# A change to a kernel

A Trainium2 kernel in Tile. Each change is traced through the code before it is run; then its result is given, and at the end why.

## The inputs

From the reference program:

~~~python
D_MODEL = 1024
BATCH = 1
SEQ = 256
DEPTH = 2
EPS = 1e-6
GLA_HEADS = 4
GLA_DK = 128
GLA_DV = 256
GLA_GATE_RANK = 16
GLA_GATE_TAU = 16.0
GLA_CHUNK = 64
GLA_PROJ = GLA_HEADS * (2 * GLA_DK + 2 * GLA_DV) + GLA_GATE_RANK
SWA_HEADS = 16
SWA_KV_HEADS = 4
SWA_GROUP = SWA_HEADS // SWA_KV_HEADS
SWA_HEAD_DIM = 64
SWA_WINDOW = 128
SWA_BLOCK = 128
ROT_DIM = SWA_HEAD_DIM // 4
ROPE_THETA = 500000.0
PEER_HEADS = 8
PEER_N_KEYS = 128
PEER_EXPERTS = PEER_N_KEYS * PEER_N_KEYS
PEER_TOPK = 16
PEER_QDIM = 256
PEER_BLOCK = 128
DEPTH_2 = 1
RET_HEADS = 4
RET_DK = 256
RET_DV = 256
RET_CHUNK = 128
MLA_HEADS = 8
MLA_NOPE = 128
MLA_ROPE = 64
MLA_V = 128
MLA_Q_LORA = 384
MLA_KV_LORA = 256
ATTN_BLOCK = 128
ROPE_THETA_2 = 10000.0
N_GROUPS = 4
EXPERTS_PER_GROUP = 8
TOP_K = 2
D_EXPERT = 256
RET_QK_W = RET_HEADS * RET_DK
RET_V_W = RET_HEADS * RET_DV
MLA_V_W = MLA_HEADS * MLA_V
IN_W = sum(SPLITS)
_drawn_inputs = setup_inputs
def setup_inputs(seed=0):
    out = dict(first_inputs(seed))
    for name, value in second_inputs(seed + 1).items():
        if name != "x":
            out[name + "_2"] = value
    return out
def setup_inputs(seed=0):
    import zlib
    import numpy as np
    out = dict(_drawn_inputs(seed))
    spreads = {}
    factors = {'norm_g': 3.077,
     'gla_b_g2': 3.75,
     'gla_norm_g': 5.56,
     'kv_mod_b': 4.792,
     'kv_norm_g': 8.0,
     'swa_sinks': 6.986,
     'norm1_2': 7.397,
     'norm2_2': 4.484,
     'q_norm_2': 8.0,
     'kv_norm_2': 8.0,
     'b_grp_2': 8.0,
     'b_exp_2': 6.089,
     'final_norm_2': 2.844}
    for name, (base, spread) in spreads.items():
        noise = np.random.default_rng([zlib.crc32(name.encode()), seed]).standard_normal(out[name].shape)
        drawn = base * np.exp(spread * noise) if base else spread * noise
        out[name] = __import__('jax').numpy.asarray(drawn.astype(out[name].dtype))
    for name, factor in factors.items():
        out[name] = (out[name] * factor).astype(out[name].dtype)
    return out
~~~

## The kernel

This version passes the check below. Parts that the changes do not touch are left out, as marked.

~~~python
import itertools
import math
from contextlib import ExitStack
import numpy as np
import concourse.bass as bass
import concourse.tile as tile
from concourse import mybir
from concourse._compat import with_exitstack
F32 = mybir.dt.float32
F32R = mybir.dt.float32r
I32 = mybir.dt.int32
U32 = mybir.dt.uint32
AFTER = mybir.DependencyInfo(mybir.DependencyClass.Sync, mybir.DependencyReason.DATA)
AF = mybir.ActivationFunctionType
OP = mybir.AluOpType
# ... lines 16 to 22 left out
STAIR_OFF = [sum(STAIR[:i]) for i in range(16)]
NCAND = sum(STAIR)
# ... lines 25 to 129 left out
class Prog:
    def __init__(self, ctx, tc, A, pages):
        self.ctx, self.tc, self.A, self.nc = ctx, tc, A, tc.nc
        nc = self.nc
        self.cp = ctx.enter_context(tc.tile_pool(name="cp", bufs=1))
# ... lines 135 to 148 left out
        self.ss, self.ss1 = [[None, None] for _ in range(2)], [[None, None] for _ in range(2)]
# ... lines 150 to 157 left out
        self.X = self.x8()
# ... lines 159 to 173 left out
    def temps(self, pool, bufs=4, width=1024):
# ... lines 175 to 179 left out
    def x8(self, dt=F32):
        return self.cp.tile([128, 2, D], dt, name="X", tag="X", bufs=1)
# ... lines 182 to 187 left out
    def fill(self, ahead):
        nc = self.nc
        while self.split_at < min(self.taken + ahead + 1, len(self.pages)):
            for src in self.pages[self.split_at + len(self.landed):self.split_at + 1 + self.early]:
                r = self.raw()[:, :src.shape[-1]]
                nc.sync.dma_start(r, src)
                self.landed.append(r)
            self.split_at += 1
            r = self.landed.pop(0)
# ... lines 197 to 205 left out
            self.ready.append((hi[:, :n], lo[:, :n]))
    def page(self, ahead=2):
        self.fill(ahead)
        self.taken += 1
        return self.ready.pop(0)
# ... lines 211 to 215 left out
    def proj_nat(self, act, K, N, outs, done=None):
        nn = (N + 511) // 512
        w = N // nn
        for o in outs:
            o.extend(self.bank("acc") for _ in range(nn))
        held = []
        for k in range(K):
            held.append(self.page(2 if done is None or k < K - 1 else 1))
            if done is not None and k == K - 2:
                continue
            for tb in range(2):
                t = slice(tb * 128, tb * 128 + 128)
                for n in range(nn):
                    c = slice(n * w, n * w + w)
# ... lines 230 to 232 left out
                    if done is not None and k == K - 1:
# ... lines 234 to 236 left out
    def proj_T(self, act, K, nchunk, outs, done=None, col=None):
        outs.extend(self.bank("acc") for _ in range((nchunk + 1) // 2))
        col = col or (lambda i: slice(i * 128, i * 128 + 128))
        held = []
        for k in range(K):
            held.append(self.page(2 if k < K - 1 else 1))
            if k == K - 2:
                continue
            for i in range(nchunk):
# ... lines 246 to 251 left out
                if k == K - 1 and done is not None and i % 2:
# ... lines 253 to 267 left out
    def work(self, n):
        for _ in range(n):
# ... lines 270 to 272 left out
    def drive(self, main, side=None):
        for _ in main:
            if side is not None:
# ... lines 276 to 301 left out
    def sums(self, tb, n, ss=None, src=None):
        if ss is None:
            ss = self.cp.tile([128, 1], F32, name="ss", tag="ss", bufs=12)
        self.ss[tb][n] = ss
        src = self.X[:, tb, n * 512:n * 512 + 512] if src is None else src
        self.nc.scalar.activation(self.tmp()[:, :512], src, AF.Square, accum_out=ss)
    def rows(self, tb, eng=None):
        e = eng or self.nc.vector
        for n in range(2):
            if self.ss[tb][n] is None:
# ... lines 312 to 335 left out
    def turned(self, tags=("tp", "tp", "tp", "gv")):
        nc = self.nc
        banks = [self.bank(t) for t in tags]
        for tb in range(2):
            if self.dg[tb] is None:
# ... lines 341 to 348 left out
    def affine(self, i, banks, a, sh, hi, lo, nch=8):
        nc = self.nc
        t = self.tmp()
        at = lambda x, j, k: x[:, (2 * j + k) * 256:(2 * j + k) * 256 + 256]
        def aff(j, k):
            c, o, b = 2 * (i + j) + k, at(t, j, k), banks[j][:, k * 256:k * 256 + 256]
            if j and sh is None:
# ... lines 356 to 358 left out
            elif sh is None:
# ... lines 360 to 373 left out
    def modulate(self, name, hi, lo, gain=None, banks=None):
        if gain is not None:
# ... lines 376 to 384 left out
    def gemv(self, cidx, w, h, ns, done):
        nc = self.nc
        acc = self.acc
        ps = self.bank("gv") if acc is None else None
# ... lines 389 to 393 left out
        for c in range(8):
# ... lines 395 to 397 left out
            if acc is None:
# ... lines 399 to 404 left out
        if acc is not None:
# ... lines 406 to 410 left out
        if acc is None:
            yield
            yield
    def mods(self, *names):
        nc, A = self.nc, self.A
        for nm in names:
# ... lines 417 to 422 left out
            ns = 2 if ng is None else 4
            m = None if ng is None else self.cp.tile([128, 2, 8], F32, name="mc_" + nm)
            for h in {"c": (0,), "d": (1,)}.get(nm[0], (0, 1)):
                def done(ps):
# ... lines 427 to 431 left out
                    if ng is None:
# ... lines 433 to 439 left out
                    cs = slice(4 * h, 4 * h + 4)
# ... lines 441 to 469 left out
    def residual(self, G, banks, tb, n, ss=None, turn=True):
        nc = self.nc
        c = slice(n * 512, n * 512 + 512)
# ... lines 473 to 477 left out
        if self.gnext is not None:
# ... lines 479 to 482 left out
        if turn and tb:
            self.diag(n, self.gnext is not None)
    def gla(self):
        nc, A, tc = self.nc, self.A, self.tc
        with tc.tile_pool(name="gp", bufs=1) as gp:
# ... lines 488 to 491 left out
            for _ in range(5):
# ... lines 493 to 499 left out
            for _ in range(4):
# ... lines 501 to 504 left out
            def start():
# ... lines 506 to 510 left out
                for _ in a0:
# ... lines 512 to 522 left out
            def gates():
# ... lines 524 to 566 left out
            def aside():
                yield from start()
                yield from gates()
# ... lines 570 to 586 left out
            def scores():
# ... lines 588 to 599 left out
                for h in range(4):
                    nc.tensor.transpose(pk[:, h * 128:h * 128 + 128], kk[:, h], self.ident)
                nc.scalar.copy(kn.rearrange("p a b -> p (a b)"), pk)
                yield
                for tb in range(2):
                    t = slice(tb * 128, tb * 128 + 128)
                    p1, p2 = self.bank("tp"), self.bank("tp")
                    for h in range(4):
                        nc.tensor.matmul(p1[:, h * 128:h * 128 + 128], lhsT=kt[:, h, t], rhs=qt[:, h, t],
                                         start=True, stop=True)
                        nc.tensor.matmul(p2[:64, h * 128:h * 128 + 128], lhsT=kd[:, h, tb * 128:tb * 128 + 64],
                                         rhs=qt[:, h, t], start=True, stop=True)
                    p1v = p1.rearrange("p (h c) -> p h c", h=4)
                    p2v = p2.rearrange("p (h c) -> p h c", h=4)
                    nc.vector.copy_predicated(sT[:, tb], tri[:, None, :].bitcast(I32).to_broadcast([128, 4, 128]), p1v)
                    nc.vector.tensor_copy(sT[:64, tb, :, 64:], p2v[:64, :, 64:])
                    yield
            def mixing():
                for i in range(2):
                    p = self.bank("tp")
                    for h in range(2):
                        nc.tensor.matmul(p[:, h * 256:h * 256 + 256], lhsT=kn[:, 2 * i + h], rhs=v[:, 0, 2 * i + h],
                                         start=True, stop=True)
                    nc.scalar.copy(st[:, 2 * i:2 * i + 2].rearrange("p a b -> p (a b)"), p)
                    yield
                for tb in range(2):
                    ps = []
                    for i in range(2):
                        p = self.bank("tp")
                        ps.append(p)
                        for hh in range(2):
                            h = 2 * i + hh
                            q = p[:, hh * 256:hh * 256 + 256]
                            nc.tensor.matmul(q, lhsT=sT[:, tb, h], rhs=v[:, tb, h], start=True, stop=tb == 0)
                            if tb:
                                nc.tensor.matmul(q, lhsT=qq[:, h], rhs=st[:, h], start=False, stop=True)
                            nc.scalar.activation(self.tmp()[:, :256], q, AF.Square,
                                                 accum_out=gss[:, tb * 4 + h:tb * 4 + h + 1])
                    r = self.rstd(gss[:, tb * 4:tb * 4 + 4], 256, 4)
                    for h in range(4):
                        nc.vector.tensor_scalar(o[:, tb, h], ps[h // 2][:, (h % 2) * 256:(h % 2) * 256 + 256],
                                                r[:, h:h + 1], None, op0=OP.mult)
                    yield
                    yield
            pv = [[], []]
            self.drive(self.proj_nat(act, 8, 1024, pv, lambda tb, n: nc.scalar.copy(
                v[:, tb, 2 * n:2 * n + 2].rearrange("p a b -> p (a b)"), pv[tb][n])), side)
            pv = [[], []]
            def gate(tb, n):
                if tb == n == 0:
                    for _ in side:
                        pass
                t = self.tmp()[:, :512]
                nc.scalar.activation(t, pv[tb][n], AF.Silu)
                d = o[:, tb, 2 * n:2 * n + 2].rearrange("p a b -> p (a b)")
                nc.vector.tensor_tensor(d, d, t, OP.mult)
            self.drive(self.proj_nat(act, 8, 1024, pv, gate), side)
            oh, ol = big("oh", F32R), big("ol", F32R)
            banks = []
            self.transpose_to(lambda tb: o[:, tb].rearrange("p a b -> p (a b)"),
                              lambda c0, n, b: banks.append(b.rearrange("p k t -> p (k t)")), tag="tp4")
            for i in (0, 2):
                self.affine(i, banks[i:i + 2], lambda c: self.glan[:, c % 2:c % 2 + 1], None, oh, ol)
            self.need("c0")
            G = self.gbcast("c0", gp.tile([128, 1024], F32, name="G"))
            y = [[], []]
            self.drive(self.proj_nat((oh, ol), 8, 1024, y, lambda tb, n: self.residual(G, y, tb, n)))
            for _ in self.zq:
                pass
            self.need("b0")
            self.acc, self.graw, self.bg, self.rate = None, self.raw, self.later, 0
    def peer(self, l, mcname, rate=0.0, due=(), fuse=False):
        nc, A, tc = self.nc, self.A, self.tc
        with tc.tile_pool(name=f"ap{l}", bufs=1) as ap:
            W = ap.tile([128, 128, 256], F32, name="A")
            flat = W.rearrange("p a b -> p (a b)")
            turn_ = [0]
            def tmp():
                i = turn_[0] = (turn_[0] + 1) % 8
                return flat[:, (16 + 4 * i) * 256:(20 + 4 * i) * 256]
# ... lines 680 to 687 stand in the diff
            xd = self.dp.tile([128, 2, D], F32, name="xd")
            nc.sync.dma_start(xd, self.X)
            self.rate, self.due = 0, due
            qT = W[:, 74:90, :]
            subk = W[:, 73].rearrange("p (s n) -> p s n", s=2)
            nc.sync.dma_start(subk, A["subk"][:, l])
            S0 = flat[:, 90 * 256:106 * 256].rearrange("p (b h s n) -> p b h s n", b=2, h=8, s=2)
            for g in range(2):
                bk = []
                self.drive(self.proj_T((xh, xl), 8, 8, bk, lambda i: nc.scalar.copy(
                    qT[:, g * 8 + 2 * i:g * 8 + 2 * i + 2], bk[i].rearrange("p (a b) -> p a b", a=2))), rest)
            def topk():
                for tb in range(2):
                    for hp in range(4):
                        b = self.bank("tp")
                        for j in range(4):
                            nc.tensor.matmul(b[:, j * 128:j * 128 + 128],
                                             lhsT=qT[:, hp * 4 + j, tb * 128:tb * 128 + 128],
                                             rhs=subk[:, j % 2], start=True, stop=True)
                        nc.scalar.copy(S0[:, tb, 2 * hp:2 * hp + 2].rearrange("p h s n -> p (h s n)"), b)
                        yield 0.1
                base = 106 * 256
                pos = [base]
                def take(*shape, dt=F32):
                    n = int(np.prod(shape))
                    v = flat[:, pos[0]:pos[0] + n]
                    pos[0] += n
                    if dt != F32:
                        v = v.bitcast(dt)
                    if len(shape) == 2:
                        v = v.rearrange("p (a b) -> p a b", a=shape[0])
                    elif len(shape) == 3:
                        v = v.rearrange("p (a b c) -> p a b c", a=shape[0], b=shape[1])
                    return v
                V, I, If = take(2, 8, 16), take(2, 8, 16, dt=U32), take(2, 8, 16)
                cand, E = take(8, NCAND), take(8, NCAND)
                CV, CI, CIf = take(8, 16), take(8, 16, dt=U32), take(8, 16)
                oh, Ev = take(3, 16, NCAND), take(8, 16)
                i1, i2, g = take(8, 16), take(8, 16), take(8, 16)
                sm, s2 = take(8), take(2, 128)
                nc.vector.tensor_tensor(s2[:, 0], self.ident, self.iota, OP.mult)
                nc.vector.tensor_reduce(tok, s2[:, 0], axis=AX.X, op=OP.add)
                def top16(src, tmp, v, i):
                    nc.vector.max(v[:, 0:8], src)
                    nc.vector.max_index(i[:, 0:8], v[:, 0:8], src)
                    nc.vector.match_replace(tmp, v[:, 0:8], src, -3.0e38)
                    nc.vector.max(v[:, 8:16], tmp)
                    nc.vector.max_index(i[:, 8:16], v[:, 8:16], tmp)
                def best(h):
                    for k in (h, h + 1):
                        top16(cand[:, k], s2[:, 0, :NCAND], CV[:, k], CI[:, k])
                        yield 1.3
                    nc.vector.tensor_copy(CIf[:, h:h + 2], CI[:, h:h + 2])
                    yield 0.9
                def numbers(h):
                    for k in (h, h + 1):
                        x = oh[:, k % 3]
                        nc.vector.tensor_tensor(x, self.iota[:, None, :NCAND].to_broadcast([128, 16, NCAND]),
                                                CIf[:, k, :, None].to_broadcast([128, 16, NCAND]), OP.is_equal)
                        yield 1.0
                        nc.vector.tensor_tensor(x, x, E[:, k:k + 1, :].to_broadcast([128, 16, NCAND]), OP.mult)
                        yield 1.0
                def total(h):
                    for k in (h, h + 1):
                        nc.vector.tensor_reduce(Ev[:, k], oh[:, k % 3], axis=AX.X, op=OP.add)
                        yield 1.0
                for tb in range(2):
                    for h in range(8):
                        for s in range(2):
                            top16(S0[:, tb, h, s], s2[:, s], V[:, s, h], I[:, s, h])
                            yield 1.7
                    nc.vector.tensor_copy(If, I)
                    nc.vector.tensor_scalar(If[:, 0], If[:, 0], 128.0, None, op0=OP.mult)
                    yield 1.5
                    for i in range(9):
                        n, o = STAIR[i], STAIR_OFF[i]
                        if i < 8:
                            sl = slice(o, o + n)
                            for dst, src in ((cand, V), (E, If)):
                                nc.vector.tensor_tensor(dst[:, :, sl], src[:, 1, :, 0:n],
                                                        src[:, 0, :, i:i + 1].to_broadcast([128, 8, n]), OP.add)
                        else:
                            for dst, src in ((cand, V), (E, If)):
                                nc.vector.tensor_tensor(dst[:, :, o:o + 8], src[:, 0, :, 8:16],
                                                        src[:, 1, :, 0:1].to_broadcast([128, 8, 8]), OP.add)
                        yield 0.4
                    w = g if tb else gate
                    for h in range(0, 8, 2):
                        yield from best(h)
                        yield from numbers(h)
                        yield from total(h)
                        p = slice(h, h + 2)
                        nc.vector.tensor_tensor(w[:, p], CV[:, p], CV[:, p, 0:1].to_broadcast([128, 2, 16]),
                                                OP.subtract)
                        nc.scalar.activation(w[:, p], w[:, p], AF.Exp)
                        if tb:
                            continue
                        nc.vector.scalar_tensor_tensor(row[:, p], Ev[:, p], 128.0,
                                                       tok[:, 0:1, None].to_broadcast([128, 2, 16]),
                                                       op0=OP.mult, op1=OP.add)
                        yield 0.2
                        nc.vector.tensor_reduce(sm[:, p], w[:, p], axis=AX.X, op=OP.add)
                        nc.vector.reciprocal(sm[:, p], sm[:, p])
                        nc.vector.tensor_tensor(w[:, p], w[:, p], sm[:, p, None].to_broadcast([128, 2, 16]), OP.mult)
                        todo.extend((k, j) for k in (h, h + 1) for j in range(16))
                        yield 0.3
                    if tb == 0:
                        continue
                    nc.vector.tensor_scalar(i1, Ev, 1.0 / 128, -127.0 / 256, op0=OP.mult, op1=OP.add)
                    nc.vector.tensor_scalar(i1, i1, 12582912.0, -12582912.0, op0=OP.add, op1=OP.add)
                    nc.vector.scalar_tensor_tensor(i2, i1, -128.0, Ev, op0=OP.mult, op1=OP.add)
                    nc.vector.tensor_reduce(sm, g, axis=AX.X, op=OP.add)
                    nc.vector.reciprocal(sm, sm)
                    nc.vector.tensor_tensor(g, g, sm[:, :, None].to_broadcast([128, 8, 16]), OP.mult)
                    yield 7.0
                    b = self.bank("tp")
                    for j, src in enumerate((i1, i2, g)):
                        nc.tensor.transpose(b[:, j * 128:j * 128 + 128], src.rearrange("p a b -> p (a b)"), self.ident)
                    nc.scalar.copy(IT, b[:, :384].rearrange("p (a b) -> p a b", a=3))
            todo, sent = [], {}
            def scatter(h, j):
                nc.gpsimd.nop()
                d = nc.gpsimd.indirect_dma_start(
                    out=gtab, out_offset=bass.IndirectOffsetOnAxis(ap=row[:, h, j:j + 1], axis=0),
                    in_=gate[:, h, j:j + 1], in_offset=None, compute_op=OP.add).ins
                for k, ds in sent.items():
                    for q in ds:
                        if j == 0 and k == h - 1:
                            tc.add_manual_dep(d, q.name, AFTER, reason="the same rows")
                        else:
                            tc.declare_no_dep(d, q, reason="one head, or behind a head's first")
                sent.setdefault(h, []).append(d)
            tk = topk()
            credit = 0.0
            NG, I0 = 32, 90
            gx = None
# ... lines 824 to 843 stand in the diff
                ob = onehot(q)
                for j in range(2):
                    t = 2 * q + j
                    nc.scalar.activation(ob[:, 1, j], self.iota, AF.Abs, scale=-1.0, bias=IT[:, 1, t:t + 1])
                    nc.vector.tensor_scalar(ob[:, 0, j], self.iota, IT[:, 0, t:t + 1], IT[:, 2, t:t + 1],
                                            op0=OP.is_equal, op1=OP.mult)
                nc.scalar.activation(ob[:, 1], ob[:, 1], AF.Relu, scale=-1.0, bias=1.0)
            def gmul(q4, m):
                b = self.bank("tp")
                bv = b.rearrange("p (j e) -> p j e", j=4)
                for j in range(4):
                    ob = onehot(2 * q4 + j // 2)
                    nc.tensor.matmul(bv[:, j], lhsT=ob[:, 1, j % 2], rhs=ob[:, 0, j % 2], start=True, stop=True)
                    if j % 2 and 2 * q4 + j // 2 + 4 < 64:
                        ghot(2 * q4 + j // 2 + 4)
                ts = slice(128 + 4 * q4, 132 + 4 * q4)
                be = bv.rearrange("p j e -> p e j")
                if m < 128:
                    nc.scalar.copy(W[:, m:, ts], be[:, m:])
                nc.vector.tensor_tensor(W[:, :m, ts], W[:, :m, ts], be[:, :m], OP.mult)
            def wsplit(g):
                t = self.act8() if g else self.x8(F32R).rearrange("p b (a t) -> p (b a) t", t=256)
                hi, lo = t[:, :4], t[:, 4:]
                self.split(W[:, 4 * g:4 * g + 4], hi, lo)
                return hi, lo
            nq = 0
            self.nlo = 0
            for i in range(128):
# ... lines 872 to 880 stand in the diff
                    credit += 1.6 if todo or sent else 2.1
                elif i == I0 - 2:
                    assert sum(tk) == 0
                    gx = self.x8().rearrange("p a b -> p (a b)")
                    for q in range(4):
                        ghot(q)
                o = self.bank("acc")[:, :256]
                for c in range(8):
                    self.mm3(o, hi[:, c], lo[:, c], xh[:, c], xl[:, c], c == 0, c == 7)
                tq = 4 * nq
                nc.scalar.activation(W[:, i, :(128 if tq else 256)], o[:, :(128 if tq else 256)], AF.Gelu)
                if tq:
                    tmp = gt[:, i % 2]
                    nc.scalar.activation(tmp[:, :tq], o[:, 128:128 + tq], AF.Gelu)
                    nc.vector.tensor_tensor(W[:, i, 128:128 + tq], W[:, i, 128:128 + tq], tmp[:, :tq], OP.mult)
                if 0 < tq < 128:
                    nc.scalar.activation(W[:, i, 128 + tq:], o[:, 128 + tq:], AF.Gelu)
                if i >= I0:
                    want = min(NG, -(-NG * (i - I0 + 1) // (126 - I0)))
# ... lines 900 to 908 stand in the diff
            def vmm(i, tb, w, p):
                t = slice(tb * 128, tb * 128 + 128)
                for n in range(2):
                    c = slice(n * 512, n * 512 + 512)
                    self.mm3(acc[tb][n], w[0][:, i % 4, t], w[1][:, i % 4, t], p[0][:, c], p[1][:, c], i == 0, i == 127)
            held = []
            for i in range(128):
                if i % 4 == 0:
                    w = pw
# ... lines 918 to 926 stand in the diff
                if i == 60:
                    self.need(f"d{l}")
                    G = self.gbcast(f"d{l}", flat[:, 48 * 256:52 * 256])
                if i == 118:
                    self.need(*self.due)
                    self.rate = 0
                    self.X = self.x8()
                    nc.sync.dma_start(self.X, xd)
                    if fuse:
                        self.gnext = flat[:, 52 * 256:56 * 256]
                        nc.sync.dma_start(self.gnext, bass.AP(tensor=A["fng"].tensor, offset=A["fng"].offset,
                                                              ap=[[0, 128], [1, D]]))
                held.append((i, p))
                if i == 126:
                    continue
                for tb in range(2):
                    t = slice(tb * 128, tb * 128 + 128)
                    for n in range(2):
                        c = slice(n * 512, n * 512 + 512)
                        for k, (hi, lo) in held:
                            self.mm3(acc[tb][n], w[0][:, k % 4, t], w[1][:, k % 4, t], hi[:, c], lo[:, c],
                                     k == 0, k == 127)
                        if i == 127:
                            self.residual(G, acc, tb, n)
                held = []
                self.tick()
            self.acc, self.gnext, self.graw = None, None, self.raw
    def rope_tab(self, pool):
        nc, A = self.nc, self.A
        inv8 = pool.tile([128, 8], F32, name="inv8")
        nc.sync.dma_start(inv8, A["cst"][:, 768:776])
        pi = pool.tile([128, 2], I32, name="pi")
        nc.sync.dma_start(pi, A["pos"], allow_slow_non_contiguous=True)
        pf = pool.tile([128, 2], F32, name="pf")
        nc.vector.tensor_copy(pf, pi)
        t = pool.tile([128, 4, 2, 8], F32, name="ang")
        r, k, co, si = (t[:, i] for i in range(4))
        nc.vector.tensor_tensor(r, pf[:, :, None].to_broadcast([128, 2, 8]),
                                inv8[:, None, :].to_broadcast([128, 2, 8]), OP.mult)
        tp = 2 * math.pi
        nc.vector.tensor_scalar(k, r, 1.0 / tp, 12582912.0, op0=OP.mult, op1=OP.add)
        nc.vector.tensor_scalar(k, k, -12582912.0, None, op0=OP.add)
        c1 = 6.28125
        c2 = float(np.float32(np.round((tp - c1) * 2.0 ** 22) / 2.0 ** 22))
        c3 = float(np.float32(tp - c1 - c2))
        for c in (c1, c2, c3):
            nc.vector.scalar_tensor_tensor(r, k, -c, r, op0=OP.mult, op1=OP.add)
        nc.vector.tensor_scalar(r, r, math.pi, -math.pi, op0=OP.min, op1=OP.max)
        nc.scalar.activation(si, r, AF.Sin)
        nc.scalar.activation(co, r, AF.Abs)
        nc.vector.tensor_scalar(co, co, -1.0, math.pi / 2, op0=OP.mult, op1=OP.add)
        nc.scalar.activation(co, co, AF.Sin)
        return co, si
    def rope8(self, x, nh, co, si, pool, tag):
        nc = self.nc
        t = pool.tile([128, 4, nh, 8], F32, name="rope8", tag=tag, bufs=2)
        a, b = x[:, :, 0:8], x[:, :, 8:16]
        c, s = (v[:, None, :].to_broadcast([128, nh, 8]) for v in (co, si))
        tt = nc.vector.tensor_tensor
        tt(t[:, 0], a, c, OP.mult)
        tt(t[:, 1], b, s, OP.mult)
        tt(t[:, 2], b, c, OP.mult)
        tt(t[:, 3], a, s, OP.mult)
        tt(a, t[:, 0], t[:, 1], OP.subtract)
        tt(b, t[:, 2], t[:, 3], OP.add)
    def pipeline(self, n, stages, side=False):
        depth = max(s for s, _ in stages)
        for step in range(n + depth):
            for s, f in stages:
                if 0 <= step - s < n:
                    f(step - s)
            yield
    def swa(self, due=()):
        nc, A, tc = self.nc, self.A, self.tc
        self.need("kv", "a1")
        with tc.tile_pool(name="sp", bufs=1) as sp:
            self.temps(sp, 4)
            hi, lo = self.act8(), self.act8()
            h2, l2 = (sp.tile([128, 8, 256], F32R, name=n) for n in ("h2", "l2"))
            banks = self.turned()
# ... lines 1007 to 1062 left out
            def scores(i):
                d = it[i]
                nb, g = d["nb"], d["g"]
                nk, t, h4 = 1 + nb, slice(nb * 128, nb * 128 + 128), slice(4 * g, 4 * g + 4)
                m, neg = mx[:, nb, 0], mx[:, nb, 1]
                s = d["s"] = sp.tile([128, 4, 256], F32, name="s", tag="s", bufs=4)
                for z in range(2):
# ... lines 1070 to 1074 left out
                    for kb in range(nk):
                        mask = caus if kb == nb else prev
                        ks = slice(kb * 128, kb * 128 + 128)
# ... lines 1078 to 1083 left out
            def exps(i):
                d = it[i]
                nb, g, s = d["nb"], d["g"], d["s"]
                nk, h4 = 1 + nb, slice(4 * g, 4 * g + 4)
# ... lines 1088 to 1094 left out
            def norms(i):
                d = it[i]
                nb, g, s = d["nb"], d["g"], d["s"]
                nk, h4 = 1 + nb, slice(4 * g, 4 * g + 4)
# ... lines 1099 to 1105 left out
            def turns(i):
                d = it[i]
                d["P"] = []
                for kb in range(1 + d["nb"]):
# ... lines 1110 to 1116 left out
                    d["P"].append(P)
            def values(i):
                d = it[i]
                nb, g = d["nb"], d["g"]
                po = d["po"] = self.bank("acc")
                for kb in range(1 + nb):
                    for z in range(2):
                        nc.tensor.matmul(po[64 * z:64 * z + 64, :256], lhsT=v[:, kb, g],
                                         rhs=d["P"][kb][:, z * 256:z * 256 + 256], start=kb == 0, stop=kb == nb)
            def evac(i):
                d = it[i]
                nb, g = d["nb"], d["g"]
                t = slice(nb * 128, nb * 128 + 128)
# ... lines 1130 to 1132 left out
            for _ in self.pipeline(8, [(4, evac), (3, turns), (0, scores), (1, exps), (1, norms), (3, values)]):
# ... lines 1134 to 1138 left out
            for _ in self.zq:
                pass
            self.acc, self.graw = None, self.raw
    def final(self, i, out):
        nc, A, tc = self.nc, self.A, self.tc
        with tc.tile_pool(name=f"fp{i}", bufs=1) as fp:
# ... lines 1145 to 1147 left out
            for tb in range(2):
# ... lines 1149 to 1151 left out
                for n in range(2):
                    x = self.X[:, tb, n * 512:n * 512 + 512]
                    nc.vector.scalar_tensor_tensor(x, x, r, g[:, n * 512:n * 512 + 512], op0=OP.mult, op1=OP.mult)
                    if out is not None:
                        nc.sync.dma_start(out[tb][:, n * 512:n * 512 + 512], x)
    def mix(self, due=(), fuse=False):
        nc, A, tc = self.nc, self.A, self.tc
        tt = nc.vector.tensor_tensor
        with tc.tile_pool(name="mo", bufs=1) as mo:
# ... lines 1161 to 1165 left out
            g2 = [big("g0"), big("g1")]
# ... lines 1167 to 1172 left out
            def ahead():
                for n in (1, 1, 1, 1, 1, 1, 1, 1, 1, 1, 1, 1, 1, 1):
                    for _ in range(n):
# ... lines 1176 to 1178 left out
                for n in (2, 2, 3, 3, 6):
                    for _ in range(n):
# ... lines 1181 to 1201 left out
    def branches(self, mi, big, act, oh, ol, gate, due, fuse, rest):
# ... lines 1203 to 1206 left out
        most, wide = (x.rearrange("p a b -> p (a b)") for x in gate)
# ... lines 1208 to 1243 left out
        def latents():
# ... lines 1245 to 1259 left out
            self.transpose_to(lambda tb: cs[:, tb], lambda c0, n, b: banks.append(b.rearrange("p k t -> p (k t)")), 5)
# ... lines 1261 to 1288 left out
        def queries():
            for g in range(2):
                bk, pq = [self.bank("acc") for _ in range(2)], self.bank("acc")
                for k in range(3):
# ... lines 1293 to 1296 left out
                    for tb in range(2):
                        t = slice(tb * 128, tb * 128 + 128)
# ... lines 1299 to 1306 left out
        def keys():
            for g in range(2):
                bk, pv = [self.bank("acc") for _ in range(2)], [self.bank("acc") for _ in range(2)]
                for k in range(2):
# ... lines 1311 to 1315 left out
                    for tb in range(2):
                        t = slice(tb * 128, tb * 128 + 128)
# ... lines 1318 to 1333 left out
        def scores(i):
            d = it[i]
            nb, hp = d["nb"], d["hp"]
            nk, t, h2 = 1 + nb, slice(nb * 128, nb * 128 + 128), slice(2 * hp, 2 * hp + 2)
# ... lines 1338 to 1345 left out
            for kb in range(nk):
                ks = slice(kb * 128, kb * 128 + 128)
# ... lines 1348 to 1355 left out
        def exps(i):
# ... lines 1357 to 1363 left out
            h2 = slice(2 * hp, 2 * hp + 2)
# ... lines 1365 to 1378 left out
        def values(i):
            d = it[i]
            nk = 1 + d["nb"]
            po = d["po"] = self.bank("tp")
            for j in range(2):
                for kb in range(nk):
                    nc.tensor.matmul(po[:, j * 128:j * 128 + 128], lhsT=v[:, kb, 2 * d["hp"] + j], rhs=d["P"][:, j, kb],
                                     start=kb == 0, stop=kb == nk - 1)
        def evac(i):
            d = it[i]
            t, h2 = slice(d["nb"] * 128, d["nb"] * 128 + 128), slice(2 * d["hp"], 2 * d["hp"] + 2)
            self.evac_split(d["po"][:, :256].rearrange("p (c t) -> p c t", c=2), oh[:, h2, t], ol[:, h2, t])
        attn = self.pipeline(8, [(3, evac), (2, turns), (0, scores), (1, exps), (2, values)])
# ... lines 1392 to 1398 left out
        for _ in attn:
# ... lines 1400 to 1408 left out
        def retention():
            def decayed(nb, h):
                t = slice(nb * 128, nb * 128 + 128)
# ... lines 1412 to 1452 left out
        for w in range(2):
            bk = []
            self.drive(self.proj_T(act, 8, 8, bk, lambda i: nc.scalar.activation(
                gate[w][:, 2 * i:2 * i + 2], bk[i].rearrange("p (a b) -> p a b", a=2), AF.Sigmoid)), ret)
        for _ in ret:
# ... lines 1458 to 1460 left out
    def expert_page(self):
        g, k, h = self.elist.pop(0)
# ... lines 1463 to 1478 left out
        self.eready.append(t.rearrange("p (j n) -> p j n", j=2))
    def expert(self):
        while len(self.eready) < len(ERING) and self.elist:
            self.expert_page()
        p = [self.eready.pop(0) for _ in range(2)]
# ... lines 1484 to 1500 left out
    def route(self, mp, xT, rs, then):
# ... lines 1502 to 1504 left out
        gate = mp.tile([128, 2, 4, 8], F32, name="gate")
# ... lines 1506 to 1518 left out
        ix = mp.tile([128, 2, 2, 8], U32, name="rti")
        ixf = mp.tile([128, 2, 2, 8], F32, name="rtif")
        iota = self.iota[:, :8]
        def one(tb):
# ... lines 1523 to 1568 left out
            tt(gate[:, tb], oh[:, :4, None].to_broadcast([128, 4, 8]), b[:, None, :].to_broadcast([128, 4, 8]), OP.mult)
        for _ in itertools.zip_longest(one(0), one(1)):
            pass
        return [x.rearrange("p b g e -> p b (g e)") for x in (gate, mask)]
    def moe(self):
        nc, A, tc = self.nc, self.A, self.tc
        tt = nc.vector.tensor_tensor
        if self.rt is None:
            self.ep = {t: self.right(t) for t in ("ew", "ez")}
            self.rt = self.right("rt")
            for _ in self.router():
                pass
        with tc.tile_pool(name="ep", bufs=1) as mp:
# ... lines 1582 to 1591 left out
            for tb in range(2):
# ... lines 1593 to 1602 left out
                rs.append(r)
            for tb in range(2):
                xn.append(mp.tile([128, 1024], F32, name=f"xn{tb}"))
                nc.scalar.activation(xn[tb], self.X[:, tb], AF.Copy, scale=rs[tb])
            acc = [[self.bank("acc") for _ in range(2)] for _ in range(2)]
# ... lines 1608 to 1610 left out
            gate, mask = self.route(mp, xT, rs, lambda: [carry(0, n) for n in range(2)])
# ... lines 1612 to 1620 left out
            def prep(g):
                es = slice(4 * g, 4 * g + 4)
# ... lines 1623 to 1625 left out
                tt(P[:, 1], P[:, 0], gate[:, :, es, None].to_broadcast([128, 2, 4, 32]), OP.mult)
                Pv = P.rearrange("p w b e s -> p w b (e s)")
                xg = mp.tile([128, 8, 128], F32, name="xg", tag="xg", bufs=1)
                for h in range(2):
                    b = self.bank("tp")
                    for k in range(4):
                        c = slice((4 * h + k) * 128, (4 * h + k) * 128 + 128)
# ... lines 1633 to 1649 left out
            def hidden(xg):
                b = self.bank("gv")
                for k in range(8):
                    w = self.expert()
                    for j in range(4):
                        s = slice(32 * j, 32 * j + 32)
# ... lines 1656 to 1660 left out
            def output(g, hd, PT, acc, done):
# ... lines 1662 to 1675 left out
                for n in range(2):
                    c = slice(n * 512, n * 512 + 512)
                    for k in range(2):
                        for j in range(4):
                            s = slice(32 * j, 32 * j + 32)
# ... lines 1681 to 1686 left out
            def done(tb, n):
                x, p = self.X[:, tb, n * 512:n * 512 + 512], acc[tb][n]
                if self.out is None:
# ... lines 1690 to 1725 left out
            if self.out is None:
# ... lines 1727 to 1738 left out
def program(ctx, tc, A, out, stages=STAGES):
# ... lines 1740 to 1742 left out
    early = {"gla": (), "peer0": ("b0",), "swa": ("kv", "a1", "c1"), "peer1": ("b1",), "mix": ("a2", "c2"),
             "moe": ("b2", "d2")}.get(stages[0], ())
# ... lines 1745 to 1747 left out
    with tc.tile_pool(name="first", bufs=1) as pool:
        P.temps(pool, 2)
        for _ in P.mods(*early):
# ... lines 1751 to 1803 left out
~~~

## The check

Each version is built for the chip and then run in the instruction-level simulator with its race detector on. The run must end, and the outputs must be finite and agree with the reference within bounds. A version can fail by a data race, a semaphore race, a deadlock, NaN or inf, wrong values, a read of memory that it has not written, or a refusal by the build. The simulator fills memory that was never written with NaN and refuses most reads of bytes that still belong to an earlier tile. Tile gives a tile its slot at its first write; tiles of one tag take their slots in the order in which the code first writes them, while other ready work may be reordered; a deadlock over slots is found when the kernel is built.

## Change 1, to the kernel above

~~~diff
--- before.py
+++ after.py
@@ -680,8 +680,9 @@
             self.tmp = tmp
             xh, xl = self.act8(), self.act8()
             rest = self.modulate(mcname, xh, xl)
-            row = ap.tile([128, 8, 16], U32, name="row")
-            gate = ap.tile([128, 8, 16], F32, name="gate")
+            rg = ap.tile([128, 2, 128], F32, name="rg")
+            row, gate = (rg[:, i].rearrange("p (a b) -> p a b", a=8) for i in range(2))
+            row = row.bitcast(U32)
             tok = ap.tile([128, 1], F32, name="tok")
             gtab = self.gd[l]
             IT = ap.tile([128, 3, 128], F32, name="IT")
@@ -824,20 +825,30 @@
             gt = ap.tile([128, 2, 128], F32, name="gt")
             g0 = ap.tile([128, 2, 128], F32, name="g0")
             gview = gtab.rearrange("(g a p t) o -> g p a (t o)", a=4, p=128, t=128)
-            gring = []
-            def gated(g):
-                w = W[:, 4 * g:4 * g + 4, :128]
-                if g == 3:
-                    x = self.x8().rearrange("p b (a t) -> p (b a) t", t=128)
-                    gring.extend(x[:, 4 * k:4 * k + 4] for k in range(4))
-                for k in range(2 if g < 3 else 1):
-                    n = slice(2 * k, 2 * k + 2) if g < 3 else slice(0, 4)
-                    t = g0 if g < 3 else gring[g % 4]
-                    d = nc.gpsimd.dma_start(t, gview[g][:, n]).ins
-                    if g == k == 0:
-                        for q in sum(sent.values(), []):
-                            tc.add_manual_dep(d, q.name, AFTER, reason="gates")
-                    nc.vector.tensor_tensor(w[:, n], w[:, n], t, OP.mult)
+            slots = {}
+            def gload(g, k=None, slot=None):
+                if k is None:
+                    if g == 3:
+                        slots["x"] = self.x8().rearrange("p b (a t) -> p (b a) t", t=128)
+                    n, t = slice(0, 4), slots["x"][:, g % 4 * 4:g % 4 * 4 + 4]
+                else:
+                    n, t = slice(2 * k, 2 * k + 2), slot
+                d = nc.sync.dma_start(t, gview[g][:, n]).ins
+                if g == k == 0:
+                    for q in sum(sent.values(), []):
+                        tc.add_manual_dep(d, q.name, AFTER, reason="gates")
+                slots[g, k] = W[:, 4 * g + n.start:4 * g + n.stop, :128], t
+            def gmult(g, k=None):
+                w, t = slots.pop((g, k))
+                nc.vector.tensor_tensor(w, w, t, OP.mult)
+            uplan = {121: [(gload, 0, 0, g0)], 122: [(gload, 0, 1, rg)], 124: [(gmult, 0, 0)],
+                     125: [(gmult, 0, 1), (gload, 1, 0, g0)], 126: [(gload, 1, 1, rg)]}
+            vplan = {0: [(gmult, 1, 0), (gmult, 1, 1), (gload, 2, 0, g0), (gload, 2, 1, rg)],
+                     3: [(gmult, 2, 0), (gmult, 2, 1)], 4: [(gload, 3)], 5: [(gload, 4)]}
+            for g in range(5, 32):
+                vplan.setdefault(4 * g - 13, []).append((gload, g))
+            for g in range(3, 32):
+                vplan.setdefault(max(8, 4 * g - 7), []).append((gmult, g))
             def onehot(q):
                 return gx[:, q % 4 * 512:q % 4 * 512 + 512].rearrange("p (s j e) -> p s j e", s=2, j=2)
             def ghot(q):
@@ -872,9 +883,7 @@
                 self.lo_every = 0 if todo or sent else 2
                 hi, lo = (x.rearrange("p (c e) -> p c e", c=8) for x in self.page())
                 if i == 127:
-                    gated(0)
                     pw = wsplit(0)
-                    gated(1)
                 if i < I0 - 2:
                     while credit > 0:
                         credit -= next(tk, 1000.0)
@@ -900,9 +909,11 @@
                     while nq < want:
                         gmul(nq, i + 1)
                         nq += 1
-                for _ in range(2 if i < 120 else 128):
+                for _ in range(2 if i < 118 else 128):
                     if todo:
                         scatter(*todo.pop(0))
+                for f, *x in uplan.get(i, ()):
+                    f(*x)
             assert len(sum(sent.values(), [])) == 128 and nq == NG
             self.lo_every = 2
             acc = [[self.bank("acc") for _ in range(2)] for _ in range(2)]
@@ -918,9 +929,8 @@
                 p = self.page(2 if i < 127 else 1)
                 if i % 4 == 1 and i + 3 < 128:
                     pw = wsplit(i // 4 + 1)
-                if i % 4 == 2 and i < 115:
-                    for g in [(2,), (3,), (4, 5)][i // 4] if i < 12 else (i // 4 + 3,):
-                        gated(g)
+                for f, *x in vplan.get(i, ()):
+                    f(*x)
                 if i == 24:
                     ring = itertools.cycle([flat[:, k * 256:k * 256 + 1024] for k in (8, 12, 16, 20)])
                     self.acc, self.graw, self.rate = flat[:, :1024], lambda: next(ring), rate
~~~

### Trace

1. Hunks in order.
   - Hunk 1: `row` and `gate` become two halves of one F32 tile `rg` [128,2,128], with `row` bitcast to U32.
   - Hunk 2: `gated` splits into `gload` (DMA, now on `nc.sync`) and `gmult` (VectorE), driven by `uplan` and `vplan`. Buffers are `g0`, `rg` and an `x8` tile (tag X, bufs=1).
   - Hunk 3: at i == 127 only `wsplit(0)` stays.
   - Hunk 4: the scatter drain starts at 118 instead of 120, and `uplan` runs after it.
   - Hunk 5: `vplan` replaces the `i % 4 == 2` calls.

2. Shapes of `rg`. `rg[:, i]` is [128,128]; the rearrange with a=8 gives [128,8,16], as both old tiles had. 8*16*4 = 512 bytes each, so `rg` is 1024 bytes and the total does not grow. Is the U32 view legal as a scatter offset? `row[:, h, j:j+1]` is still a [128,1] U32 access. The kernel bitcasts views elsewhere, both in `take` (U32 outputs of `max_index`) and in `tri[:, None, :].bitcast(I32)`. The write `scalar_tensor_tensor(row[:, p], ...)` goes through the same U32 view, so conversion to integer happens as before. Whether `IndirectOffsetOnAxis` looks past the view's dtype is not printed; a small remainder stays there.

3. Who still needs `row` or `gate` when `rg` is overwritten? Writes to them happen only for tb == 0 (`w = g if tb else gate`, and `if tb: continue` before `row`). `assert sum(tk) == 0` at i = 88 shows topk is finished by then. The remaining readers are the 128 scatters. `todo` gets its entries inside topk, so nothing is added after 88. From i = 118 the `range(128)` loop would empty whatever is left of it. `gload(0, 1, rg)` is traced at i = 122, so all 128 readers precede it in the code, and the write-after-read edges run from each scatter to that DMA. The data cannot be overwritten under a scatter.

4. Are the gtab reads ordered behind the scatters? At 121, `gload(0, 0, g0)` sees `sent` complete and takes `tc.add_manual_dep(d, q.name, AFTER, ...)` for all 128. `gload(0, 1, rg)` has no manual edge, and two DMAs on one queue are not ordered in completion by the Trainium skill's DMA page. Could it read gtab early? Its destination `rg` was read by every scatter (row word and gate word), so its issue waits for their full completion anyway. That closes it without relying on queue order.

5. The later loads.
   - `gload(1, 0, g0)` at 125 rewrites `g0` behind `gmult(0, 0)` at 124, which itself waited for load (0,0).
   - `gload(1, 1, rg)` at 126 is behind `gmult(0, 1)` at 125.
   - The group 2 loads at v-loop 0 are listed after both group 1 multiplies in the same list.
   - Group 3 and up write the x8 slot, which is free only after the matmuls on `wsplit(0)`. `wsplit(0)` itself reads W rows 0 to 3 after `gmult(0, *)`, hence after the first loads.
   
   Every gtab read therefore lies behind the scatters by waits, even if the scheduler moves ready work.

6. Is each group multiplied before it is split? `wsplit(g)` runs at i = 4g-3 for g >= 1.
   - Group 0: multiplies at 124 and 125, split at 127.
   - Group 1: multiplies at v 0, split at v 1.
   - Group 2: multiplies at 3, split at 5.
   - Group 3: max(8,5) = 8, split at 9.
   - Group 4: max(8,9) = 9, split at 13. Iteration 9 does `wsplit(3)` first, which is another group.
   - Group 17: 61, split at 65.
   - Group 31: 117, split at 121.
   
   All 32 groups are covered once: 0 in `uplan`, 1 and 2 in the literal `vplan`, 3 to 31 in the second loop. The Gelu writes of rows 4g..4g+3 come from i <= 127 of the first loop. Group 1 rows are long done, and group 31's rows 124..127 are written before v 0.

7. Dictionary and plan keys. Loads for g >= 5 are at 4g-13 = 7, 11, ..., 111; multiplies are at 8, 9, 13, ..., 117. `gload(3)` is at 4 and `gload(4)` at 5, so `slots["x"]` exists before group 4. Each pop follows its load: (3) 4 then 8, (4) 5 then 9, (5) 7 then 13, (6) 11 then 17. `gload(g)` stores the key (g, None) and `gmult(g)` pops (g, None). `g == k == 0` is false for k None. No iteration number in the plan is skipped: the `continue` at 126 comes after the plan line.

8. Ring slots in the x8 tile. [128,2,1024] with t=128 gives 16 rows, so four slots of four rows. Slot 3 is loaded at 4, multiplied at 8, and reloaded for group 7 at 15. In general reload at 4g-13 follows `gmult(g-4)` at 4g-23. Group 31 finishes at 117, and `self.X = self.x8()` comes at 118, so the ring is not read after the next X tile.

9. The earlier claim of tag X. The ring was first written at i = 6; now at i = 4. Does anything still read `wsplit(0)` then? `if i % 4 == 0: w = pw` switches to `wsplit(1)` (an act8 tile) at the start of 4. `held` is emptied after each trip except 126, so the matmuls of i = 3 are the last readers of the old tile. The tag order stays gx, wsplit(0), ring, X. gx ends with nq = 32: at i = 125 want = ceil(32*36/36) = 32, before 127.

10. Could the new waits on the sync queue close a cycle with the pages? The DMA at 121 holds page loads behind it until the scatters finish. The scatters need `rg`, the zeroed table and each other, none of which comes from a later page. `gload(3)` waits for the matmuls of i = 3; their page loads were issued by `fill` in earlier trips, and page 4's `fill` precedes it. The g0/rg reloads wait on multiplies whose inputs are earlier loads. Every edge points back in the code, so no ring forms.

11. Operands. gview[g][:, n] is [128,2,128] for k = 0, 1 and [128,4,128] otherwise, matching `g0`, `rg` and the ring slot. It is an F32 to F32 plain copy, which needs no cast or accumulate, so the sync queue may carry it. W slices use `4 * g + n.start`, right for both halves. The multiply has both SBUF inputs starting at partition 0, so no quadrant difference arises.

12. Regions of W reused later. At i = 24 the raw ring takes rows 8 to 23; group 5 was split at 17. Rows 0 to 3 were split at 127. G at 60 takes rows 48 to 51, group 12, split at 45. At 118 rows 52 to 55, group 13, were split at 49. No late `gmult` touches them, since group g is multiplied before its split.

13. The drain change from 120 to 118. `lo_every` depends on `todo or sent`, and `sent` stays non-empty once the first scatter is traced, so the paging is unchanged. `assert len(...) == 128` holds.

14. Weighing. No fault was met. The riskiest new access is the DMA of group 0's second half into `rg`, over the scatter offsets and gates; it is closed by tracing all scatters by i = 118 at the latest and by each scatter reading `rg`. A small doubt remains over the bitcast view as an indirect offset. The forecast is that this version passes.

Verdict before the run: it passes the check (chance of passing: 88 in 100).

### Result

The version passed the check.

## Why change 1 passed

A near version deadlocked:

~~~text
DeadlockException: Deadlock detected!
Tile X_10150 (needed by I-10151, InstDMACopy from kernel.py::944) is waiting for a slot of tag 'X' (without tag= or offset=, a tile's tag is its name) of pool 'cp' (bufs=1); all of that tag's slots are held by X_7791.
If the tiles on a line above must be live at the same time, raise bufs= for their tag or give some of them another tag.
  line 1810, in kernel: with tile.TileContext(nc) as tc:
~~~

From that version to this one:

~~~diff
--- before.py
+++ after.py
@@ -847,7 +847,7 @@
                      3: [(gmult, 2, 0), (gmult, 2, 1)], 4: [(gload, 3)], 5: [(gload, 4)]}
             for g in range(5, 32):
-                vplan.setdefault(4 * g - 11, []).append((gload, g))
+                vplan.setdefault(4 * g - 13, []).append((gload, g))
             for g in range(3, 32):
-                vplan.setdefault(4 * g - 4, []).append((gmult, g))
+                vplan.setdefault(max(8, 4 * g - 7), []).append((gmult, g))
             def onehot(q):
                 return gx[:, q % 4 * 512:q % 4 * 512 + 512].rearrange("p (s j e) -> p s j e", s=2, j=2)
~~~

The tightest place is tag `X` of pool `cp`, `bufs=1`. From i = 4 the group ring `slots["x"]` holds its only slot. At i = 118 `self.X = self.x8()` is followed by `nc.sync.dma_start(self.X, xd)`, the new tile's first write, which needs that slot released. The line `vplan.setdefault(max(8, 4 * g - 7), []).append((gmult, g))` puts group 31's multiply, the ring's last reader, at 4·31 − 7 = 117, one trip earlier.

The near version used `4 * g - 4`: group 30 at 116, but group 31 at 120, after the new X's first write. The message names that DMA copy waiting for tag `X`, held by X_7791, which is the ring. Its last reader came later in the code. Likely the multiply, or work queued ahead of it, sat behind the blocked copy, for instance through page loads on `nc.sync`; the message does not print that leg.

The load shift, 113 to 111 for group 31, was before 118 either way. The lower bound 8 keeps group 3 at 8 instead of 5, four trips after its load at 4.

The rule, that a one-slot tag is free only after every access of its holder, comes from the message and from Tile's slot handling. The deadlock arose in the build, so no program reached a chip.

The trace in hindsight. Step 8 decided it: group 31 multiplies at 117, and the next X tile is first written at 118. Its ring recount holds, with reload at 4g − 13 after the multiply of g − 4 at 4g − 23. Step 9 rightly closed the other end, the ring's first write at 4 against the readers of `wsplit(0)`. Step 14 ranked the DMA into `rg` as riskiest, while the near version broke at the X slot. The pass settles the bitcast offset doubt of step 2 for the build and simulator only. Step 10 leans on left-out parts of `fill` and of the table zeroing, and it does not list the X copy at 118, which step 8 covers.

To carry over. When loads and uses of a ring held in a one-buffer tag are rescheduled by formula, evaluate the formula for the last group and check that its last read is traced before the first write of that tag's next tile.
